# A change to a kernel

A Trainium2 kernel in raw Bass. Each change is traced through the code before it is run; then its result is given, and at the end why.

## The inputs

From the reference program:

~~~python
D_MODEL = 1024
BATCH = 1
SEQ = 256
DEPTH = 2
N_A_LAYERS = DEPTH // 2
N_B_LAYERS = DEPTH - N_A_LAYERS
D_FF = 256 * ((8 * D_MODEL // 3 + 255) // 256)
CONV_WIDTH = 3
HEAD_DIM = 64
N_HEADS = D_MODEL // (2 * HEAD_DIM)
Q_BLOCK = 128
EPS = 1e-6
LAMBDA_STD = 0.1
DEPTH_2 = 1
A_HEADS = 4
A_DK = 128
A_DV = 128
A_CHUNK = 64
A_QK_W = A_HEADS * A_DK
A_V_W = A_HEADS * A_DV
B_HEADS = 8
B_KV_GROUPS = 2
B_HPG = B_HEADS // B_KV_GROUPS
B_HEAD_DIM = 64
B_Q_W = B_HEADS * B_HEAD_DIM
B_KV_W = B_KV_GROUPS * B_HEAD_DIM
CMP_LEN = 32
CMP_STRIDE = 16
CMP_HIDDEN = 256
SEL_LEN = 64
SEL_TOPK = 16
WINDOW = 512
FORCE_SCORE = 1e4
NEG = -1e30
ROPE_THETA = 500000.0
ROT_DIM = B_HEAD_DIM // 4
D_FF_2 = 4 * D_MODEL
IN_SIZES = [A_QK_W, A_QK_W, A_V_W, A_V_W,
            B_Q_W, 6 * B_KV_W, 3 * B_HEADS,
            2 * D_MODEL]
N_IN = int(sum(IN_SIZES))
SPLIT_POINTS = [int(v) for v in np.cumsum(IN_SIZES)[:-1]]
_drawn_inputs = setup_inputs
def setup_inputs(seed=0):
    out = dict(first_inputs(seed))
    for name, value in second_inputs(seed + 1).items():
        if name != "x":
            out[name + "_2"] = value
    return out
def setup_inputs(seed=0):
    import zlib
    import numpy as np
    out = dict(_drawn_inputs(seed))
    spreads = {}
    factors = {'g_kv': 3.3,
     'g_subln': 4.71,
     'norm1_g_2': 7.3,
     'lb_param_2': 4.169,
     'hgrn_norm_g_2': 8.0,
     'cmp_pe_k_2': 23.133,
     'cmp_pe_v_2': 50.597,
     'cmp_w1_k_2': 3.743,
     'cmp_w2_k_2': 3.594,
     'norm2_g_2': 16.845,
     'final_g_2': 7.725}
    for name, (base, spread) in spreads.items():
        noise = np.random.default_rng([zlib.crc32(name.encode()), seed]).standard_normal(out[name].shape)
        drawn = base * np.exp(spread * noise) if base else spread * noise
        out[name] = __import__('jax').numpy.asarray(drawn.astype(out[name].dtype))
    for name, factor in factors.items():
        out[name] = (out[name] * factor).astype(out[name].dtype)
    return out
~~~

## The kernel

This version passes the check below. Parts that the changes do not touch are left out, as marked.

~~~python
import math
from contextlib import ExitStack
import numpy as np
import concourse.bass as bass
from concourse import mybir
from concourse.alu_op_type import AluOpType as ALU
F32 = mybir.dt.float32
F32R = mybir.dt.float32r
I32 = mybir.dt.int32
ACT = mybir.ActivationFunctionType
AX = mybir.AxisListType
P = 128
D = 1024
KT = D // P
TT = 2
S = TT * P
# ... lines 17 to 19 left out
D_FF2 = 4 * D
STEPS2 = D_FF2 // 512
EPS = 1e-6
# ... lines 23 to 36 left out
class Entry:
    def __init__(self, slot, raw_before, split_before, kt, cols, split, pieces, step):
        self.step = step
        self.slot, self.raw_before, self.split_before = slot, raw_before, split_before
# ... lines 41 to 47 left out
    def add(self, slot, kt, cols, pieces, split=True, step=0):
# ... lines 49 to 132 left out
        for nn in range(2):
# ... lines 134 to 139 left out
def two_blocks(nc, a, out, stop=None):
    ctx = ExitStack()
    with ctx:
        def sb(name, shape, dt=F32):
            return ctx.enter_context(nc.sbuf_tensor(name, shape, dt))
        def sem(name):
            return ctx.enter_context(nc.semaphore(name))
        st = plan(a)
        ent, seg = st.entries, st.segment
# ... lines 149 to 151 left out
        x = sb("x", [P, TT, D])
# ... lines 153 to 155 left out
        htl = sb("htl", [P, 4, S], F32R)
        hid = sb("hid", [P, TT, 512])
        sg = sb("sg", [P, TT, 512])
        proj = sb("proj", [P, TT * N_IN])
        gain = sb("gain", [P, 2, D])
        tmp = sb("tmp", [P, TT, D])
        junk = sb("junk", [P, D])
        ident = sb("ident", [P, P])
        rows1 = proj[:, 2 * N_IN - 2 * P:2 * N_IN - P]
        rows2 = proj[0:N_SM2, 2 * N_IN - P:2 * N_IN]
        warm = sb("warm", [P, 1])
        col1 = sb("col1", [P, P])
        col2 = sb("col2", [P, N_SM2])
        ssq = sb("ssq", [P, 40])
        msq = sb("msq", [P, 40])
        rs = sb("rs", [P, 40])
        r8 = sb("r8", [P, TT])
        nhalf = sb("nhalf", [P, 16])
        quads = sb("quads", [P, 32])
        GU = ctx.enter_context(nc.psum_tensor("GU", [P, 2, 512], F32))
        DD = ctx.enter_context(nc.psum_tensor("DD", [P, 4, 512], F32))
        TB = ctx.enter_context(nc.psum_tensor("TB", [P, 2, 512], F32))
        loaded = [sem(f"loaded{i}") for i in range(4)]
        hi_done = [sem(f"hi_done{i}") for i in range(4)]
        lo_done = [sem(f"lo_done{i}") for i in range(4)]
        used = [sem(f"used{i}") for i in range(4)]
        gu_ready = sem("gu_ready")
        gu_used = [sem(f"gu_used{i}") for i in range(2)]
        d_ready = sem("d_ready")
        d_used = [sem(f"d_used{i}") for i in range(2)]
        t_ready = [sem(f"t_ready{i}") for i in range(2)]
        t_used = [sem(f"t_used{i}") for i in range(2)]
        xh_done = sem("xh_done")
        hth_done = [sem(f"hth_done{i}") for i in range(2)]
        sg_done = [sem(f"sg_done{i}") for i in range(2)]
        tail_hi = sem("tail_hi")
        h_ready = [sem(f"h_ready{i}") for i in range(2)]
        x_ready = sem("x_ready")
        x_loaded = [sem(f"x_loaded{i}") for i in range(2)]
        gains_loaded = sem("gains_loaded")
        early_loaded = [sem(f"early_loaded{i}") for i in range(2)]
        early_hi = [sem(f"early_hi{i}") for i in range(3)]
        early_lo = [sem(f"early_lo{i}") for i in range(2)]
        xd_ready, xd_used = sem("xd_ready"), sem("xd_used")
        small_loaded = sem("small_loaded")
        gain_loaded = [sem("gain_loaded0"), sem("gain_loaded1")]
        ssq_ready = sem("ssq_ready")
        rs_ready = sem("rs_ready")
        act_chain, dve_chain, pool_chain = sem("act_chain"), sem("dve_chain"), sem("pool_chain")
        const_ready = sem("const_ready")
        cols_t = sem("cols_t")
        cols_ready = sem("cols_ready")
        rb_ready, row_t, row_ready = sem("rb_ready"), sem("row_t"), sem("row_ready")
        w_ready, w_gate = sem("w_ready"), sem("w_gate")
        w_copied, w_used, w_scaled, w_hid, w_low = ([sem(f"{x_}{i}") for i in range(2)] for x_ in (
            "w_copied", "w_used", "w_scaled", "w_hid", "w_low"))
        out_ready, out_done, scaled, end_ready = sem("out_ready"), sem("out_done"), sem("scaled"), sem("end_ready")
        half_ready, half_sum, top_scaled, top_ready = (sem(x_) for x_ in ("half_ready", "half_sum", "top_scaled", "top_ready"))
        def view(buf, e):
            return buf[:, 0:e.kt * e.cols].rearrange("p (k n) -> p k n", k=e.kt)
        NORMS = ["pre0", "post0", "pre1", "post1", "pre2", "post2", "pre3", "post3", "pre5", "post4",
                 "pre6", "post5", "pre7", "pre8", "final"]
        ncol = {name: 2 * i for i, name in enumerate(NORMS)}
        ncol["pre4"] = ncol["pre3"]
        GAIN = [a["g_norm"][l, j:j + 1, :] for l in range(2) for j in (1, 3, 5)] + [a["final_g_2"].unsqueeze(0)]
        HALF = [0.5, 1.0, 0.5, 0.5, 1.0, 0.5]
        SQUARES = [("pre0", 0), ("pre0", 1)]
        for i, name in enumerate(("pre1", "pre2", "pre3", "pre5", "pre6", "pre7")):
            SQUARES += [(f"post{i}", 0), (f"post{i}", 1), (name, 0), (name, 1)]
        SQUARES += [("pre8", 0), ("pre8", 1), ("final", 0), ("final", 1)]
        def order(name, t=1):
            return SQUARES.index(("pre3" if name == "pre4" else name, t)) + 1
        def rcol(name, tt):
            c = ncol[name] + tt
            return rs[:, c:c + 1]
        def gcols(first):
            return lambda k: col1[:, first + k:first + k + 1]
        PRE = {"pre0": gcols(0), "pre1": gcols(16), "pre2": gcols(32), "pre3": gcols(R_GKV),
               "pre4": gcols(48), "pre5": gcols(64), "pre6": gcols(80), "pre7": gcols(R_N1),
               "pre8": gcols(R_N2)}
        def P3(lo, n, base=0, width=N_IN):
            return proj[:, base:base + TT * width].rearrange("p (t n) -> p t n", t=TT)[:, :, lo:lo + n]
        V_AT, KTOK_AT = 0, 2048
        KT_AT, QT_AT, O_AT = 4096, 6144, 8192
        vtok = proj[:, V_AT:V_AT + 2048].rearrange("p (t n) -> p t n", t=TT)
        ktok = proj[:, KTOK_AT:KTOK_AT + 2048].rearrange("p (t n) -> p t n", t=TT)
        kT = proj[:, KT_AT:KT_AT + 2048].rearrange("p (h n) -> p h n", h=8)
        qT = proj[:, QT_AT:QT_AT + 2048].rearrange("p (h n) -> p h n", h=8)
        otok = proj[:, O_AT:O_AT + 2048].rearrange("p (t n) -> p t n", t=TT)
        class Places:
            def __init__(self):
                self.next, self.gu, self.d, self.t, self.xh, self.hth = 0, 0, 0, [0, 0], 0, 0
                self.d0, self.x, self.h = 0, 0, 0
                self.w, self.rows = 0, 0
        def ffn_shape(name):
            return (STEPS2, 2) if name == "ff" else (STEPS, 1)
        SMALL_LOADS = 9
        small = sb("small", [P, 1056])
        mk = sb("mk", [P, 448])
        sm = sb("sm", [P, 2, 2, 3 * P])
        at = sb("at", [P, 2, 6 * P])
        psc = sb("psc", [P, 2, 3 * P])
        rrow, rcols = psc[:, 0, 0:S], psc[:, 1, 0:S].rearrange("p (t n) -> p t n", t=TT)
        def pair_of(p):
            return (GU, TB)[p][:, :, :].rearrange("p a (u n) -> p a u n", u=2)
        def both(t):
            return t.rearrange("p (a n) -> p a n", a=2)
        lamv = small[:, 0:256].rearrange("p (i d) -> p i d", i=4)
        nmx = small[:, 256:264].rearrange("p (b c q) -> p b c q", b=2, c=2)
        den = small[:, 264:272].rearrange("p (b c q) -> p b c q", b=2, c=2)
        rden = small[:, 272:280].rearrange("p (b c q) -> p b c q", b=2, c=2)
        rl = small[:, 280:284].rearrange("p (b q) -> p b q", b=2)
        nlam = small[:, 284:285]
        lsum = small[:, 286:288]
        lexp = small[:, 288:290]
        gsub = small[:, 290:291]
        oss, omsq, ro = small[:, 296:312], small[:, 312:328], small[:, 328:344]
        flat = tmp[:, :, :].rearrange("p t n -> p (t n)")
        zconv = [[flat[:, 1024 * h + 512 * b:1024 * h + 512 * b + 512] for b in range(2)] for h in range(2)]
        cu_ready, tap_ready, conv_hi, conv_split = sem("cu_ready"), sem("tap_ready"), sem("conv_hi"), sem("conv_split")
        r8_ready, lam_loaded, lam_sums, lam_exp = sem("r8_ready"), sem("lam_loaded"), sem("lam_sums"), sem("lam_exp")
        sc_ready, sc_used, mx_ready, exp_done = sem("sc_ready"), sem("sc_used"), sem("mx_ready"), sem("exp_done")
        a_ready, pv_ready, pv_used = sem("a_ready"), sem("pv_ready"), sem("pv_used")
# ... lines 279 to 334 left out
        hk, he, hx, kltok = tmp[:, 0, :], tmp[:, 1, :], g0, junk[:, :]
# ... lines 336 to 342 left out
        vbd = junk[0:120, 0:512]
        w2kk = junk[:, 512:768].rearrange("p (h u d) -> p h u d", h=2, u=2)
        g1x = junk[:, 768:1008].rearrange("p (h g e c) -> p h g e c", h=2, g=2, e=4)
# ... lines 346 to 384 left out
        def _(sp):
# ... lines 386 to 396 left out
            def load_gain(i):
                if i >= 2:
                    sp.wait_ge(x_ready, 4 * (i - 1))
                sp.dma_start(gain[:, i % 2, :], GAIN[i].broadcast_to([P, D])).then_inc(gain_loaded[i % 2], 16)
# ... lines 401 to 409 left out
            def ffn_loads(name, done=0, then=None):
# ... lines 411 to 413 left out
                if then:
                    then()
# ... lines 416 to 441 left out
            ffn_loads("ffn0", done=4, then=first_gains)
# ... lines 443 to 462 left out
            sp.dma_start(out[0, P:S, 640:D], tmp[:, 1, 640:D]).then_inc(out_done, 16)
            sp.wait_ge(out_done, 48)
        @block.tensor
        def _(pe):
# ... lines 467 to 472 left out
            def x_half(dst, e, half, first_k, last, d=0, done=None, read=None, rows=False, between=None, after=4):
# ... lines 474 to 476 left out
                seq = [(k, t) for t in range(TT) for k in range(4)] if last or rows else \
                      [(k, t) for k in range(4) for t in range(TT)]
                for i, (k, t) in enumerate(seq):
# ... lines 480 to 482 left out
                    mm = mm3(dst[t][:, 0:m], xh[:, kk, ts], xl[:, kk, ts], wh[:, k, :], wl[:, k, :],
                             start=(half == 0 and k == 0), stop=(last and k == 3))
                    if last and i == 3:
# ... lines 486 to 515 left out
            def x_hi(dst, e, half, t):
                ts, m = slice(t * P, (t + 1) * P), e.cols
                pe.wait_ge(hi_done[e.slot], e.split_before + 1)
# ... lines 519 to 561 left out
            def group(which, between=None, after=4):
# ... lines 563 to 567 left out
                else:
                    read, dst, done = (d_used, n.d), [DD[:, 0, :], DD[:, 2, :]], d_ready
# ... lines 570 to 572 left out
            def last_group_by_rows():
                e0, e1 = ent[n.next:n.next + 2]
                n.next += 2
                for t in range(TT):
                    if n.d:
                        pe.wait_ge(d_used[t], n.d)
                    for half, e in enumerate((e0, e1)):
                        if t == 0:
                            pe.wait_ge(lo_done[e.slot], e.raw_before + 1)
                        elif half:
# ... lines 583 to 587 left out
                    if t == 0:
                        mm.then_inc(d_ready, 1)
                n.d += 1
            def full_to_dd(between=None, early=((0, 0), (0, 1), (1, 0))):
# ... lines 592 to 608 left out
                part(0, 1, 1).then_inc(d_ready, 1)
# ... lines 610 to 615 left out
            def ffn(name):
# ... lines 617 to 620 left out
                def hidden_ready(t, last):
                    if nd == 1:
                        pe.wait_ge(gu_used[t], gu0 + 1 + last)
                    else:
                        pe.wait_ge(h_ready[t], sq0 + 1 + last)
# ... lines 626 to 651 left out
                def down(g, es, d, start):
                    for b, e in enumerate(es):
# ... lines 654 to 656 left out
                        elif not start:
# ... lines 658 to 717 left out
                def tail(at):
# ... lines 719 to 725 left out
                    down_rows(d1, 2, 0, stop=True).then_inc(d_ready, 1)
# ... lines 727 to 737 left out
                def tail2(at):
# ... lines 739 to 754 left out
                    mm.then_inc(d_ready, 1)
# ... lines 756 to 788 left out
            def pe_conv():
                cu, bg = P3(D, D, 0, 3 * D), P3(0, D, 0, 3 * D)
# ... lines 791 to 823 left out
                part(0, 1, 1).then_inc(d_ready, 1)
# ... lines 825 to 830 left out
            def pe_attention():
# ... lines 832 to 835 left out
                def q_block(k, t):
# ... lines 837 to 844 left out
                    if k == 7 and t == 0:
                        mm.then_inc(d_ready, 1)
# ... lines 847 to 953 left out
                o_blocks(1, 0, (6, 7)).then_inc(d_ready, 1)
# ... lines 955 to 962 left out
            def pe_mixers():
# ... lines 964 to 1262 left out
                w_out(0, 1, 1).then_inc(d_ready, 1)
# ... lines 1264 to 1332 left out
            def idle_products(count):
                for _ in range(count):
                    pe.matmul(GU[:, 1, 0:P], ident[:, :], ident[:, :], start=True, stop=True)
            pe.wait_ge(const_ready, 1)
            idle_products(6)
            pe.wait_ge(gains_loaded, 16)
            pe.transpose(DD[:, 3, 0:96], rows1[0:96, :], ident[0:96, 0:96]).then_inc(cols_t, 1)
            pe.wait_ge(x_loaded[0], 16)
            first_bank(0, 0)
            first_bank(0, 1)
            idle_products(2)
            ffn("ffn0")
            pe_conv()
            ffn("ffn1")
            head()
            group("d")
            group("gu")
            for t in range(TT):
                pe.wait_ge(gu_used[t], n.gu - 1)
                pe.wait_ge(d_used[t], n.d)
            prep(ktok)
            last_group_by_rows()
            ffn("ffn2")
            head()
            pe_attention()
            ffn("ffn3")
            pe_mixers()
            ffn("ff")
            assert n.next == len(ent)
        @block.scalar
        def _(act):
            n = Places()
            n.ssq = 0
            def split(e, d=0):
                if e.split:
                    s, size = e.slot, e.kt * e.cols
                    act.wait_ge(loaded[s], (d + e.raw_before + 1) * 32)
                    if e.split_before or not isinstance(d, int):
                        act.wait_ge(used[s], d + e.split_before)
                    nc.scalar.activation(whi[s][:, 0:size], raw[s][:, 0:size], ACT.Copy).then_inc(hi_done[s], 1)
            def split_to(i):
                while n.next < min(i, len(ent)):
                    split(ent[n.next])
                    n.next += 1
            def prep_bank(cols, t, b):
                n.t[b] += 1
                act.wait_ge(t_ready[b], n.t[b])
                for kk in range(4):
                    ins = nc.scalar.activation(xh[:, 4 * b + kk, t * P:(t + 1) * P], TB[:, b, kk * P:(kk + 1) * P], ACT.Copy,
                                               scale=cols(4 * b + kk))
                ins.then_inc(xh_done, 1)
            def sumsq(name, t):
                c = ncol[name] + t
                act.wait_ge(ssq_ready, n.ssq)
                n.ssq += 1
                assert n.ssq == order(name, t)
                nc.scalar.activation(junk[:, :], x[:, t, :], ACT.Square, accum_out=ssq[:, c:c + 1]).then_inc(ssq_ready, 1)
            def post_sq(i, t, last):
                if t == 0:
                    n.d += 1
                    act.wait_ge(d_ready, n.d)
                else:
                    act.wait_ge(used[last.slot], last.split_before + 1)
                c = ncol[f"post{i}"] + t
                act.wait_ge(ssq_ready, n.ssq)
                n.ssq += 1
                assert n.ssq == order(f"post{i}", t)
                nc.scalar.activation(junk[:, :], DD[:, 2 * t:2 * t + 2, :].rearrange("p a n -> p (a n)"),
                                     ACT.Square, accum_out=ssq[:, c:c + 1]).then_inc(ssq_ready, 1)
            def enter(pre, then, last, i=None):
                if i is not None:
                    post_sq(i, 1, last)
                if pre not in ("pre0", "pre4"):
                    act.wait_ge(x_ready, 4 * (n.x - 1) + 2)
                    sumsq(pre, 0)
                if pre != "pre0":
                    split_to(seg[then] + 3)
                prep_bank(PRE[pre], 1, 0)
                prep_bank(PRE[pre], 1, 1)
                if pre != "pre4":
                    if n.x:
                        act.wait_ge(x_ready, 4 * n.x)
                    sumsq(pre, 1)
                split_to(seg[then] + 4)
            def after_rows(i, pre, then):
                last = ent[seg[then] - 1]
                split_to(seg[then] + 1)
                if i is not None:
                    post_sq(i, 0, last)
                else:
                    n.d += 1
                n.x += 1
                split_to(seg[then] + 2)
                for b in range(2):
                    prep_bank(PRE[pre], 0, b)
                enter(pre, then, last, i)
            def evacuate(name, seg_name, groups, dst, scale=None, first=0, later=None):
                base = seg[seg_name]
                for g in range(first, groups[0]):
                    if g % 2 == 0:
                        n.gu += 1
                        act.wait_ge(gu_ready, n.gu)
                        src, read = GU[:, 0, :], gu_used[0]
                    else:
                        n.d += 1
                        act.wait_ge(d_ready, n.d)
                        src, read = DD[:, 0, :], d_used[0]
                    if g == 0:
                        act.wait_ge(rs_ready, order(name))
                        if scale is not None:
                            act.wait_ge(r8_ready, 1)
                    m = ent[base + 2 * g].cols
                    nc.scalar.activation(dst(g, 0), src[:, 0:m], ACT.Copy,
                                         scale=rcol(name, 0) if scale is None else scale[:, 0:1]).then_inc(read, 1)
                    if g + 2 < groups[1]:
                        split_to(base + 2 * (g + 2) + 2)
                    if later:
                        later(g)
            def ffn(name, pre, i=None, pre_next=None, then="end"):
                steps, nd = ffn_shape(name)
                per, t0, gu0, w0 = 2 + nd, list(n.t), n.gu, n.w
                n.rows += 1
                base = seg[name]
                first1, later1 = ent[base + 1], ent[base + 3]
                def hidden_hi(g, d):
                    for b in range(nd):
                        if g == 0:
                            act.wait_ge(t_ready[b], t0[b] + 1)
                            src = DD[:, 1 + 2 * b, :]
# ... lines 1462 to 1466 left out
                def gate_rows(last, t):
                    if t == 0:
                        act.wait_ge(gu_ready, gu0 + 1 + last)
                    elif not last:
                        act.wait_ge(used[first1.slot], first1.split_before + 1)
                    else:
                        act.wait_ge(used[later1.slot], later1.split_before + steps - 1)
# ... lines 1474 to 1479 left out
                def inner_low_sums(p, g, d):
                    if p == 0:
                        act.wait_ge(w_ready, d + w0 + g)
                    else:
                        act.wait_ge(used[later1.slot], d + later1.split_before + g)
# ... lines 1485 to 1506 left out
                if pre == "pre0":
                    act.wait_ge(rs_ready, order(pre, 0))
                    gate_rows(0, 0)
                    split_to(base + 4)
                    act.wait_ge(rs_ready, order(pre))
# ... lines 1512 to 1515 left out
                else:
                    split_to(base + 4)
                    act.wait_ge(rs_ready, order(pre))
# ... lines 1519 to 1526 left out
                if nd == 1:
# ... lines 1528 to 1533 left out
                    last = ent[e + 1]
                    split_to(seg[then] + 1)
                    post_sq(i, 0, last)
# ... lines 1537 to 1539 left out
                    split_to(seg[then] + 2)
                    for b in range(2):
                        prep_bank(PRE[pre_next], 0, b)
                    enter(pre_next, then, last, i)
                else:
# ... lines 1545 to 1558 left out
                    act.wait_ge(rs_ready, order("final", 0))
# ... lines 1560 to 1562 left out
                    nc.scalar.activation(junk[:, 0:512], x[:, 1, 0:512], ACT.Square, accum_out=ssq[:, c:c + 1]).then_inc(half_sum, 1)
                    act.wait_ge(x_ready, 4 * (n.x - 1) + 4)
                    nc.scalar.activation(junk[:, 512:D], x[:, 1, 512:D], ACT.Square, accum_out=ssq[:, c + 1:c + 2])\
                        .then_inc(ssq_ready, 1)
                    n.ssq += 1
                    act.wait_ge(scaled, 2)
                    act.wait_ge(rs_ready, order("final", 1))
                    nc.scalar.activation(tmp[:, 1, 640:D], tmp[:, 1, 640:D], ACT.Copy, scale=rcol("final", 1)).then_inc(end_ready, 1)
# ... lines 1571 to 1597 left out
            def act_attention():
# ... lines 1599 to 1603 left out
                def exps(h):
# ... lines 1605 to 1608 left out
                    for c in range(2):
                        for qi in range(TT):
                            e = nc.scalar.activation(sm[:, b, c, keys(qi)], banks[:, c, keys(qi)], ACT.Exp,
                                                     bias=nmx[:, b, c, qi:qi + 1], accum_out=den[:, b, c, qi:qi + 1])
# ... lines 1613 to 1644 left out
                act.wait_ge(d_ready, n.d)
# ... lines 1646 to 1674 left out
            def act_mixers():
                def group(g):
                    if g in (1, 3):
                        n.d += 1
                        act.wait_ge(d_ready, n.d)
# ... lines 1680 to 1684 left out
                    if g == 0:
                        act.wait_ge(rs_ready, order("pre7"))
# ... lines 1687 to 1743 left out
                def exps(u):
                    b = u % 2
                    act.wait_ge(mx_ready, u + 1)
                    for c in range(2):
                        for qi in range(TT):
                            e = nc.scalar.activation(sm[:, b, c, keys(qi)], DD[:, 2 * b + c, keys(qi)], ACT.Exp,
                                                     bias=nmx[:, b, c, qi:qi + 1], accum_out=den8[:, u, c, qi:qi + 1])
# ... lines 1751 to 1778 left out
                def merge_gate(i):
                    for t in range(TT):
                        act.wait_ge(gu_used[t], g6 + 4)
                    mg = P3(C_MG + D * i, D)
                    nc.scalar.activation(mg, mg, ACT.Sigmoid).then_inc(mg_ready, 1)
                def branch_done(q):
                    for e in ent[seg["branch"] + q:seg["branch"] + q + 2]:
                        act.wait_ge(used[e.slot], e.split_before + 1)
# ... lines 1787 to 1851 left out
                act.wait_ge(used[ga.slot], ga.split_before + 1)
# ... lines 1853 to 1856 left out
                act.wait_ge(used[gb.slot], gb.split_before + 1)
# ... lines 1858 to 1895 left out
            first_hi(1, 0, (early_loaded[1], 32), early_hi[1])
            first_bank(1, 0)
            first_hi(1, 2, (loaded[1], 32), hi_done[1])
            first_bank(1, 1)
            first_hi(2, 0, (loaded[2], 32), early_hi[2])
            act.wait_ge(x_loaded[1], 16)
            sumsq("pre0", 1)
            n.next = 3
            ffn("ffn0", "pre0", 0, "pre1", "conv_in")
            evacuate("pre1", "conv_in", (6, 7), lambda g, t: P3(CONV_COLS[g], 512, 0, 3072)[:, t, :], later=act_conv)
            split_to(seg["conv_out"] + 3)
            act_conv_hi(1)
            split_to(seg["conv_out"] + 4)
            after_rows(1, "pre2", "ffn1")
            ffn("ffn1", "pre2", 2, "pre3", "kv")
            evacuate("pre3", "kv", (3, 4), kv_dst)
            act_copy_transposed(kT)
            split_to(seg["ffn2"] + 2)
            evacuate("pre3", "kv", (4, 4), kv_dst, first=3)
            for b in range(2):
                prep_bank(PRE["pre4"], 0, b)
            enter("pre4", "ffn2", None)
            ffn("ffn2", "pre4", 3, "pre5", "q")
            act_attention()
            after_rows(4, "pre6", "ffn3")
            ffn("ffn3", "pre6", 5, "pre7", "w_in")
            act_mixers()
            after_rows(None, "pre8", "ff")
            ffn("ff", "pre8")
        @block.vector
        def _(dve):
            n = Places()
            n.sg, n.chain, n.th = 0, 0, 0
            def chain(ins):
                n.chain += 1
                ins.then_inc(dve_chain, 1)
                dve.wait_ge(dve_chain, n.chain)
            def split(e, d=0):
                if e.split:
                    s, size = e.slot, e.kt * e.cols
                    dve.wait_ge(hi_done[s], d + e.split_before + 1)
                    nc.vector.tensor_tensor(wlo[s][:, 0:size], raw[s][:, 0:size], whi[s][:, 0:size].bitcast(F32),
                                            ALU.subtract).then_inc(lo_done[s], 1)
            def split_to(i):
                while n.next < min(i, len(ent)):
                    split(ent[n.next])
                    n.next += 1
            def prep_bank(cols, t, b):
                n.t[b] += 1
                n.xh += 1
                dve.wait_ge(xh_done, n.xh)
                ts = slice(t * P, (t + 1) * P)
                for kk in range(4):
                    k = 4 * b + kk
                    ins = nc.vector.scalar_tensor_tensor(
# ... lines 1951 to 1962 stand in the diff
                ins.then_inc(d_used[t], 1)
            def post_x(i, t, nn):
                if nn == 0:
                    dve.wait_ge(rs_ready, order(f"post{i}", t))
                    dve.wait_ge(d_used[t], n.d)
                cs = slice(512 * nn, 512 * nn + 512)
                nc.vector.scalar_tensor_tensor(out=x[:, t, cs], in0=tmp[:, t, cs], scalar=rcol(f"post{i}", t),
# ... lines 1970 to 1976 stand in the diff
                    split_to(seg[then] + 3)
                for b in range(2):
                    prep_bank(PRE[pre], 1, b)
                split_to(seg[then] + (3 if then[:2] == "ff" else 4))
            def after_rows(i, pre, then):
                split_to(seg[then] + 1)
                post_tmp(i, 0)
                post_x(i, 0, 0)
                post_x(i, 0, 1)
                split_to(seg[then] + 2)
                for b in range(2):
                    prep_bank(PRE[pre], 0, b)
                enter(pre, then, i)
            def add_rows(t, last):
                if t == 0:
                    n.d += 1
                    dve.wait_ge(d_ready, n.d)
                else:
                    dve.wait_ge(used[last.slot], last.split_before + 1)
                for nn in range(2):
                    cs = slice(512 * nn, 512 * nn + 512)
                    nc.vector.tensor_tensor(x[:, t, cs], x[:, t, cs], DD[:, 2 * t + nn, :], ALU.add).then_inc(x_ready, 1)
            def evacuate(name, seg_name, groups, dst, scale=None, after=None, first=0, later=None):
                base = seg[seg_name]
                dve.wait_ge(rs_ready, order(name))
                if scale is not None:
                    dve.wait_ge(r8_ready, 1)
                for g in range(first, groups[0]):
                    e = ent[base + 2 * g + 1]
                    dve.wait_ge(used[e.slot], e.split_before + 1)
                    if g % 2 == 0:
                        n.gu += 1
                        src, read = GU[:, 1, :], gu_used[1]
                    else:
                        n.d += 1
                        src, read = DD[:, 2, :], d_used[1]
                    nc.vector.tensor_scalar(dst(g, 1), src[:, 0:e.cols], rcol(name, 1) if scale is None else scale[:, 1:2],
                                            None, ALU.mult).then_inc(read, 1)
                    if after:
                        after(g)
                    if g + 2 < groups[1]:
                        split_to(base + 2 * (g + 2) + 2)
                    if later:
                        later(g)
            def wait_results():
                for t in range(TT):
                    dve.wait_ge(gu_used[t], n.gu)
                    dve.wait_ge(d_used[t], n.d)
            def ffn(name, pre, i=None, pre_next=None, then="end"):
                steps, nd = ffn_shape(name)
                per, gu0, sg0, hth0, w0 = 2 + nd, n.gu, n.sg, n.hth, n.w
                base = seg[name]
                def hidden_lo(g, d):
                    for b in range(nd):
# ... lines 2031 to 2035 left out
                def hidden_rows(last, t):
                    if nd == 1:
                        dve.wait_ge(sg_done[t], sg0 + 1 + last)
# ... lines 2039 to 2041 left out
                    else:
                        dve.wait_ge(gu_used[t], gu0 + 1 + last)
# ... lines 2044 to 2076 left out
                dve.wait_ge(rs_ready, order(pre, 0) if pre == "pre0" else order(pre))
# ... lines 2078 to 2087 left out
                if nd == 1:
# ... lines 2089 to 2096 left out
                    split_to(seg[then] + 1)
                    post_tmp(i, 0)
# ... lines 2099 to 2102 left out
                    split_to(seg[then] + 2)
                    for b in range(2):
                        prep_bank(PRE[pre_next], 0, b)
                    enter(pre_next, then, i)
# ... lines 2107 to 2123 left out
            def dve_cu(g):
                if g in (1, 4):
                    half, p3 = g // 4, P3(0, 3 * D, 0, 3 * D)
# ... lines 2127 to 2131 left out
                    cs = slice(D + 512 * half, D + 512 * half + 512)
                    us = slice(2 * D + 512 * half, 2 * D + 512 * half + 512)
# ... lines 2134 to 2173 left out
            def dve_attention():
# ... lines 2175 to 2237 left out
                dve.wait_ge(used[e.slot], e.split_before + 1)
# ... lines 2239 to 2268 left out
            def dve_final():
# ... lines 2270 to 2273 left out
                for nn in range(2):
# ... lines 2275 to 2277 left out
                    else:
                        dve.wait_ge(used[ent[-1].slot], ent[-1].split_before + 1)
# ... lines 2280 to 2283 left out
                dve.wait_ge(rs_ready, order("final", 1))
                nc.vector.tensor_scalar(tmp[:, 1, 0:640], tmp[:, 1, 0:640], rcol("final", 1), None, ALU.mult).then_inc(out_ready, 1)
            def dve_mixers():
# ... lines 2287 to 2295 left out
                def group(g):
                    e = ent[seg["w_in"] + 2 * g + 1]
                    dve.wait_ge(used[e.slot], e.split_before + 1)
# ... lines 2299 to 2308 left out
                dve.wait_ge(rs_ready, order("pre7"))
# ... lines 2310 to 2349 left out
                def evac(g):
                    e = ent[win_at(g) + 1]
                    dve.wait_ge(used[e.slot], e.split_before + 1)
# ... lines 2353 to 2476 left out
                def merge_a(nn, t):
# ... lines 2478 to 2481 left out
                    else:
                        dve.wait_ge(used[e.slot], e.split_before + 1)
                    src = (GU if nn == 0 else DD)[:, t, :]
                    nc.vector.tensor_tensor(merged[:, t, cs], src, P3(C_MG + 512 * nn, 512)[:, t, :], ALU.mult).then_inc(br_used[nn], 1)
                def merge_b(nn, t):
# ... lines 2487 to 2490 left out
                    else:
                        dve.wait_ge(used[e.slot], e.split_before + 1)
                    src = DD[:, 2 + t, :] if nn == 0 else GU[:, t, :]
                    part = states[:, t, :]
                    chain(nc.vector.tensor_tensor(part, src, P3(C_MG + D + 512 * nn, 512)[:, t, :], ALU.mult))
# ... lines 2496 to 2638 left out
                    ins = nc.vector.scalar_tensor_tensor(
                        out=xl[:, k, ts], in0=(TB, DD)[t][:, b, kk * P:(kk + 1) * P], scalar=PRE["pre0"](k),
                        in1=xh[:, k, ts].bitcast(F32), op0=ALU.mult, op1=ALU.subtract)
                ins.then_inc(t_used[b] if t == 0 else xd_used, 1)
            def first_lo(s, k0, hi, done):
                dve.wait_ge(hi, 1)
                wl, wr, wh = (view(buf[s], ent[s])[:, k0:k0 + 2, :] for buf in (wlo, raw, whi))
                nc.vector.tensor_tensor(wl, wr, wh.bitcast(F32), ALU.subtract).then_inc(done, 1)
            def first_hi(s, k0, loads, done):
                dve.wait_ge(*loads)
                nc.vector.tensor_copy(view(whi[s], ent[s])[:, k0:k0 + 2, :], view(raw[s], ent[s])[:, k0:k0 + 2, :]).then_inc(done, 1)
            first_hi(0, 0, (early_loaded[0], 32), early_hi[0])
            first_bank(0, 0)
            first_lo(0, 0, early_hi[0], early_lo[0])
            first_lo(0, 2, hi_done[0], lo_done[0])
            first_bank(0, 1)
            first_lo(1, 0, early_hi[1], early_lo[1])
            first_bank(1, 0)
            first_lo(1, 2, hi_done[1], lo_done[1])
            first_hi(2, 2, (loaded[2], 32), hi_done[2])
            first_bank(1, 1)
            n.t, n.xh, n.next = [1, 1], 4, 2
            dve.wait_ge(early_hi[2], 1)
            split_to(3)
            ffn("ffn0", "pre0", 0, "pre1", "conv_in")
            dve_setup()
            evacuate("pre1", "conv_in", (6, 7), lambda g, t: P3(CONV_COLS[g], 512, 0, 3072)[:, t, :], after=dve_cu, later=dve_conv)
            dve_conv_split(1)
            split_to(seg["conv_out"] + 4)
            after_rows(1, "pre2", "ffn1")
            ffn("ffn1", "pre2", 2, "pre3", "kv")
            evacuate("pre3", "kv", (3, 4), kv_dst)
            dve_copy_transposed(kT)
            split_to(seg["ffn2"] + 2)
            for b in range(2):
                prep_bank(PRE["pre4"], 0, b)
            evacuate("pre3", "kv", (4, 4), kv_dst, first=3)
            enter("pre4", "ffn2")
            ffn("ffn2", "pre4", 3, "pre5", "q")
            dve_attention()
            after_rows(4, "pre6", "ffn3")
            ffn("ffn3", "pre6", 5, "pre7", "w_in")
            dve_mixers()
            ffn("ff", "pre8")
            dve_final()
        @block.gpsimd
        def _(pool):
            count = [0]
            def chain(ins):
                count[0] += 1
                ins.then_inc(pool_chain, 1)
                pool.wait_ge(pool_chain, count[0])
            def norm(cols, s_, m_, r_, width, ready):
                chain(nc.gpsimd.tensor_scalar(m_, s_, 1.0 / width, EPS, ALU.mult, ALU.add))
                nc.gpsimd.tensor_tensor(r_, m_, nhalf[:, 0:cols], ALU.pow).then_inc(ready, 1)
            def norms(first, last):
                for i in range(order(first, 0) - 1, order(last)):
                    c = ncol[SQUARES[i][0]] + SQUARES[i][1]
                    pool.wait_ge(ssq_ready, i + 1)
                    norm(1, ssq[:, c:c + 1], msq[:, c:c + 1], rs[:, c:c + 1], D, rs_ready)
            done = [0]
            def row_columns(name):
                pool.wait_ge(rs_ready, order(name))
                c = ncol[name]
                nc.gpsimd.tensor_copy(rcols, rs[:, c:c + TT].unsqueeze(2).broadcast_to([P, TT, P])).then_inc(rb_ready, 1)
            def inner_scales(name):
                steps, nd = ffn_shape(name)
                w0 = done[0]
                done[0] += steps - 2
                rows2 = rrow.unsqueeze(1).broadcast_to([P, 2, S])
                def scale(t, made, sem, d):
                    pool.wait_ge(made, d + w0 + 1)
                    nc.gpsimd.tensor_tensor(both(t), both(t), rows2, ALU.mult).then_inc(sem, 1)
                def step(d):
                    scale(hid[:, 0, :], w_used[0], w_scaled[0], d)
                    if nd == 1:
                        scale(sg[:, 0, :], w_gate, w_scaled[1], d)
                    else:
                        scale(hid[:, 1, :], w_used[1], w_scaled[1], d)
                row_columns({"ffn0": "pre0", "ffn1": "pre2", "ffn2": "pre4", "ffn3": "pre6", "ff": "pre8"}[name])
                pool.wait_ge(row_ready, FFNS.index(name) + 1)
                with pool.Fori(0, steps - 2) as i:
                    step(i)
            chain(nc.gpsimd.memset(ident[:, :], 0.0))
            nc.gpsimd.affine_select(out=ident[:, :], in_=ident[:, :], compare_op=ALU.not_equal, fill=1.0, base=0,
                                    pattern=[[-1, P]], channel_multiplier=1).then_inc(const_ready, 1)
            nc.gpsimd.memset(nhalf[:, :], -0.5)
            chain(nc.gpsimd.memset(mk[:, :], 0.0))
            for lo_, n_ in ((0, P), (P, 64)):
                nc.gpsimd.affine_select(out=mk[:, lo_:lo_ + n_], in_=mk[:, lo_:lo_ + n_], compare_op=ALU.not_equal, fill=1.0, base=0,
                                        pattern=[[-1, n_]], channel_multiplier=1)
            nc.gpsimd.affine_select(out=mk[:, 192:192 + P], in_=mk[:, 192:192 + P], compare_op=ALU.is_ge, fill=NEG, base=0,
                                    pattern=[[-1, P]], channel_multiplier=1)
            for base, part in ((64, slice(0, 64)), (-64, slice(64, P))):
                chain(nc.gpsimd.memset(cst[:, 0:P], 0.0))
                chain(nc.gpsimd.affine_select(out=cst[:, 0:P], in_=cst[:, 0:P], compare_op=ALU.is_ge, fill=NEG, base=base,
                                              pattern=[[-1, P]], channel_multiplier=1))
                chain(nc.gpsimd.tensor_copy(mk[part, 320:320 + P], cst[part, 0:P]))
            chain(nc.gpsimd.memset(cst[:, :], 1.0))
            nc.gpsimd.memset(coef[:, 0:S:CH], 0.0)
            chain(nc.gpsimd.affine_select(out=m64, in_=m64, compare_op=ALU.is_ge, fill=0.0, base=0,
                                          pattern=[[1, P]], channel_multiplier=-1))
            nc.gpsimd.memset(m64[0:CH, CH:P], 0.0)
            chain(nc.gpsimd.memset(cmask, 1.0))
            chain(nc.gpsimd.affine_select(out=cmask, in_=cmask, compare_op=ALU.is_ge, fill=0.0, base=-31,
                                          pattern=[[P, TT], [-16, NCMP]], channel_multiplier=1))
            nc.gpsimd.tensor_scalar(cneg, cmask, -1.0, -NEG, ALU.add, ALU.mult)
            nc.gpsimd.memset(kcB, 0.0)
            chain(nc.gpsimd.memset(bdiag, 1.0))
            chain(nc.gpsimd.affine_select(out=bdiag, in_=bdiag, compare_op=ALU.is_ge, fill=0.0, base=0,
                                          pattern=[[-NCMP, 8]], channel_multiplier=1))
            chain(nc.gpsimd.affine_select(out=bdiag, in_=bdiag, compare_op=ALU.is_ge, fill=0.0, base=NCMP - 1,
                                          pattern=[[NCMP, 8]], channel_multiplier=-1))
            freqs = np.float32(500000.0) ** (-np.arange(0, 2 * ROT, 2, dtype=np.float32) / np.float32(2 * ROT))
            for i in range(ROT):
                ins = nc.gpsimd.memset(invf[:, i:i + 1], float(freqs[i]))
# ... lines 2755 to 2762 left out
            pool.wait_ge(rs_ready, order("pre5"))
            nc.gpsimd.tensor_scalar(r8[:, :], rs[:, ncol["pre5"]:ncol["pre5"] + 2], 0.125, None, ALU.mult).then_inc(r8_ready, 1)
# ... lines 2765 to 2768 left out
            norms("post4", "pre6")
# ... lines 2770 to 2775 left out
            pool.wait_ge(ssq_ready, order("final", 0))
            c = ncol["final"]
            norm(1, ssq[:, c:c + 1], msq[:, c:c + 1], rs[:, c:c + 1], D, rs_ready)
            pool.wait_ge(half_sum, 1)
            chain(nc.gpsimd.tensor_scalar(msq[:, c + 1:c + 2], ssq[:, c + 1:c + 2], 1.0 / D, EPS, ALU.mult, ALU.add))
            pool.wait_ge(ssq_ready, order("final", 1))
            chain(nc.gpsimd.tensor_scalar(msq[:, c + 2:c + 3], ssq[:, c + 2:c + 3], 1.0 / D, msq[:, c + 1:c + 2], ALU.mult, ALU.add))
            nc.gpsimd.tensor_tensor(rs[:, c + 1:c + 2], msq[:, c + 2:c + 3], nhalf[:, 0:1], ALU.pow).then_inc(rs_ready, 1)
# ... lines 2784 to 2788 left out
def kernel(**inputs):
# ... lines 2790 to 2799 left out
    out = nc.dram_tensor("out_0", (1, S, D), F32, kind="ExternalOutput").ap()
    two_blocks(nc, args, out)
    return _run(nc, [arrays], core_ids=[0]).results[0]["out_0"]
~~~

## The check

Each version is built for the chip and then run in the instruction-level simulator with its race detector on. The run must end, and the outputs must be finite and agree with the reference within bounds. A version can fail by a data race, a semaphore race, a deadlock, NaN or inf, wrong values, a read of memory that it has not written, or a refusal by the build. The simulator fills memory that was never written with NaN and refuses most reads of bytes that still belong to an earlier tile.

## Change 1, to the kernel above

~~~diff
--- before.py
+++ after.py
@@ -1951,12 +1951,14 @@
                         out=xl[:, k, ts], in0=TB[:, b, kk * P:(kk + 1) * P], scalar=cols(k),
                         in1=xh[:, k, ts].bitcast(F32), op0=ALU.mult, op1=ALU.subtract)
                 ins.then_inc(t_used[b], 1)
-            def post_tmp(i, t):
+            def post_tmp(i, t, last=None):
                 if t == 0:
                     n.d += 1
                     dve.wait_ge(gain_loaded[i % 2], 16 * (i // 2 + 1))
-                dve.wait_ge(ssq_ready, order(f"post{i}", t))
-                for nn in range(2):
+                    dve.wait_ge(d_ready, n.d)
+                else:
+                    dve.wait_ge(used[last.slot], last.split_before + 1)
+                for nn in (1, 0):
                     cs = slice(512 * nn, 512 * nn + 512)
                     ins = nc.vector.scalar_tensor_tensor(out=tmp[:, t, cs], in0=DD[:, 2 * t + nn, :], scalar=HALF[i],
                                                          in1=gain[:, i % 2, cs], op0=ALU.mult, op1=ALU.mult)
@@ -1970,7 +1972,7 @@
                                                in1=x[:, t, cs], op0=ALU.mult, op1=ALU.add).then_inc(x_ready, 1)
             def enter(pre, then, i=None):
                 if i is not None:
-                    post_tmp(i, 1)
+                    post_tmp(i, 1, ent[seg[then] - 1])
                     post_x(i, 1, 0)
                     post_x(i, 1, 1)
                 if pre != "pre0":
~~~

### Trace

1. The diff, hunk by hunk.
- Hunk 1a: DVE `post_tmp` gains `last`. The wait `dve.wait_ge(ssq_ready, order(f"post{i}", t))` is removed. For t=0 it becomes `wait_ge(d_ready, n.d)`, for t=1 `wait_ge(used[last.slot], last.split_before + 1)`.
- Hunk 1b: the loop runs `nn` in (1, 0). It reads `DD[:, 2t+nn, :]` and `gain`, writes `tmp[:, t, cs]`, and the last instruction increments `d_used[t]`.
- Hunk 2: `enter` passes `ent[seg[then] - 1]` as `last`.

2. Are the new waits satisfiable, and do they order the PE writes? ACT's `post_sq` makes the same waits: `act.wait_ge(d_ready, n.d)` and `act.wait_ge(used[last.slot], last.split_before + 1)`, with `last = ent[seg[then] - 1]` in `after_rows`. In ACT's `ffn`, `last = ent[e + 1]`, and `e` is defined in lines left out. DVE's `n.d` must follow the PE group count, since `add_rows` waits on `d_ready` at `n.d` and `post_x` waits on `d_used[t]` at `n.d`. The other calls, `post_tmp(i, 0)`, need no `last`. With matching counts the DVE read follows the matmuls that fill `DD`, and no cycle is added.

3. What did the removed wait order? `SQUARES` gives pre0 1 and 2, post0 3 and 4, pre1 5 and 6, post1 7 and 8, and so on up to post5 at 23 and 24. `ssq_ready` reaches those values only through ACT's instruction
`activation(junk[:, :], DD[:, 2 * t:2 * t + 2, :]..., ACT.Square, accum_out=...).then_inc(ssq_ready, 1)`.
So the old wait placed DVE's reads of `DD` after ACT had finished reading the same two banks.

4. Which banks are involved? `DD` is [128, 4, 512] fp32, so each `DD[:, j, :]` is 2048 bytes per partition, one bank, over all 128 partitions and all four quadrants. For t=0 ACT reads banks 0 and 1 in one instruction; DVE reads bank 1, then bank 0. For t=1 ACT reads banks 2 and 3; DVE reads bank 3, then bank 2.

5. First trip, i=0, t=0, at the end of `ffn0`. ACT runs `split_to(seg[then] + 1)`, waits `d_ready >= n.d` and `ssq_ready >= 2`, then squares banks 0 and 1. DVE runs `split_to(seg[then] + 1)`, waits `gain_loaded[0] >= 16` and `d_ready >= n.d`, then reads. Does anything put DVE after the Square? DVE's `split` waits on `hi_done`, which ACT raises in a `split` issued before `post_sq`, so it says nothing of the Square. `rs_ready >= 3` in `post_x` does follow the Square through Pool's `norms`, but it comes after the reads. Does anything put ACT after DVE? `post_sq` waits on neither `d_used` nor `x_ready`. Some lines around the call are left out, but both engines are released by the one `d_ready` increment, and the printed lines hold no edge between them.

6. Middle trip, i=1 through `after_rows(1, "pre2", "ffn1")`, fully printed. t=0 has the same shape as step 5. For t=1, ACT issues `prep_bank(.., 0, b)` twice, then `post_sq(1, 1, last)`. DVE's `prep_bank` waits `xh_done`, raised by ACT's copies issued before the Square, and then enters `post_tmp(1, 1, ...)`. Banks 2 and 3 are read by both engines with no order. The last trip, i=5 (orders 23, 24, `gain_loaded[1] >= 48`), repeats it.

7. Is read against read a fault? The Trainium skill, "PSUM — Partial Sum Buffer", states that two different engines on one bank and quadrant at once raise `PSUM_COLLISION`, a ScalarE read with a VectorE read included, even on disjoint columns, and that colliding readers mostly get wrong data. It asks for a semaphore guard by bank and quadrant. Does the reversed `nn` order close this? It only staggers timing: ACT crosses from bank 0 to bank 1 while DVE crosses from bank 1 to bank 0, and no semaphore ties the crossing. The suspicion stands.

8. Remaining places. PE's overwrite of `DD` waits on `d_used[t]`, which formerly implied that ACT's Square was done. It no longer does, so a later matmul into `DD` could meet ACT's read unless PE's other waits (through `x_ready`, which follows `rs_ready`) cover it; most of those PE lines are left out. The `d_used[t]` increment now rides on the nn=0 instruction. The same PSUM page gives VectorE's queue as strict FIFO, and the increment is still on the second of the two instructions; `post_x` waits on it before reading `tmp`. The write to `tmp` also loses this wait as its order after earlier ACT work, though `hi_done` in DVE's `split` still orders it after ACT's compute before that split; ACT's uses of `tmp` aliases lie in omitted lines. Operands are unchanged: one PSUM input, one SBUF input. No space is added.

9. Weighing. The semaphore targets mirror ACT's, so a deadlock or a semaphore race is unlikely. Values would be right in a simulator that ignored bank conflicts between two readers, which leaves a modest chance of passing. The missing order between ACT's Square and DVE's `scalar_tensor_tensor` on `DD` banks 0 and 1 is structural, present on every schedule, and first met at i=0, t=0. A possible PE write against ACT's read ranks second and falls in the same class. The forecast is a data race reported as a PSUM bank conflict.

Verdict before the run: it fails with a data race (chance of passing: 10 in 100).

### Result

The version failed with a data race.

~~~text
PsumBankConflict: PSUM bank conflict (core 0): Activation READ(DD) and the earlier DVE READ(DD) both use PSUM bank 2, partitions 0-31, and nothing orders them: the earlier instruction is DVE instruction #97 and engine Activation is only synchronized with DVE instructions through #94.
Prior Instruction I-7338 : DVE TensorScalarPtr out=[dt.float32@tmp_set:[[2048, 128], [1, 512]]] in=[dt.float32@DD_set:[[2048, 128], [1, 512]], 0.5, dt.float32@gain_set:[[2048, 128], [1, 512]]] op0=AluOpType.mult reverse0=False op1=AluOpType.mult reverse1=False apply_transpose=False is_tensor_scalar_addr=False is_scalar_tensor_tensor=True is_tensor_tensor_scan=False negate_second_output=False  update:S[d_used0]++1
Current Instruction I-6036 : ACT Activation wait:S[ssq_ready]>=2 out=[dt.float32@junk_set:[[1024, 128], [1, 1024]], dt.float32@ssq_set+2:[[40, 128], [1, 1]]] in=[dt.float32@DD_set:[[2048, 128], [1, 1024]], 0, 1, 0] func=ActivationFunctionType.Square  update:S[ssq_ready]++1
~~~

## Trying a fix

Steps 5 to 7 found this fault. The Activation `Square` waiting `ssq_ready>=2` and DVE #97, the `nn=0` read raising `d_used0`, share PSUM bank 2; Activation knows DVE only through #94. A repair must order the reads; making ACT wait keeps the early DVE start, at both `t`.

~~~diff
--- before.py
+++ after.py
@@ -1394,4 +1394,5 @@
                 else:
                     act.wait_ge(used[last.slot], last.split_before + 1)
+                act.wait_ge(d_used[t], n.d)
                 c = ncol[f"post{i}"] + t
                 act.wait_ge(ssq_ready, n.ssq)
~~~

`d_used[t]` rises on the second DVE read, so every `Square` follows both reads. DVE needs nothing from that `Square` before them, so no cycle appears. `d_used` no longer protects `Square` from PE overwriting `DD`; the path through `ssq_ready`, `rs_ready` and `x_ready` likely does, since PE needs the updated `x` first. Unprinted PE lines, the ACT count `n.d` and earlier `tmp` uses remain risks, but passing is more likely. Chance of passing: 77 in 100.

The patched version passed the check.

The run confirms that ordering the two readers clears the check; a chip was not tried. The patch cures: ACT now waits for both DVE reads, giving up overlap of its `Square` with them. "every `Square` follows both reads" is too wide: those of `sumsq` have no such wait. `d_used[t]` still precedes the `Square`; cover for the PE's next write to `DD` was guessed from left-out lines, and the run reported no conflict there.

## Why change 1 failed

The rule comes from the Trainium skill, "PSUM — Partial Sum Buffer": two engines must not use one bank and quadrant unordered, even when both only read.

Before the change, `dve.wait_ge(ssq_ready, order(f"post{i}", t))` held DVE until the `Square` of the same `DD` rows had completed.

A chip would be harmed when the reads overlap in time: the skill reports `PSUM_COLLISION`, status 1004, and mostly wrong data (not run).

The trace in hindsight. Step 7 decided it, on steps 4 and 5: the removed wait was the order between two readers of one bank, and reversing `nn` adds no semaphore. Step 3 overstates one point: only the `post` counts of `ssq_ready` come from the Square of `DD`, while the `pre` counts, such as 5 and 6, come from `sumsq` on `x`. Its conclusion stands.

The first result settles step 9's doubt: the simulator reports read against read. It confirms step 5's trip, i=0, t=0, and shows that no left-out line orders that pair. Step 4 counts banks within `DD`; its bank 0 is the message's bank 2.

The patched version keeps the change's `used` waits and the early reads into `tmp`, and passed. Step 8's possible PE write against ACT's read and its `tmp` question therefore raised no report in that run; which left-out waits cover the PE write is not shown.

To carry over. When a reader's wait on another engine's semaphore is replaced by a wait on the matmul's, list every engine that reads or writes the same PSUM bank and quadrant and check that semaphores still order each pair of accesses on different engines. Reading the banks in opposite order is no substitute.
